# A change to a kernel

A Trainium2 kernel in raw Bass. Each change is traced through the code before it is run; then its result is given, and at the end why.

## The inputs

From the reference program:

~~~python
D_MODEL = 2048
BATCH = 1
SEQ = 512
DEPTH = 1
PLE_DIM = 256
ATT_HEADS = 16
ATT_HD = 64
ATT_W = ATT_HEADS * ATT_HD
ROT_DIM = ATT_HD // 4
ROPE_THETA = 500000.0
DILATION_CFG = ((128, 1), (512, 4), (2048, 16))
HG_HEADS = 8
HG_DK = 128
HG_DV = 128
HG_W = HG_HEADS * HG_DV
HG_F = HG_HEADS * HG_DK
HG_CHUNK = 64
MIX_W = ATT_W + HG_W
SPLITS = (ATT_W, ATT_W, ATT_W, ATT_W,
          HG_F, HG_F, HG_F, HG_W, HG_W)
IN_W = sum(SPLITS)
SPLIT_IDX = [int(i) for i in np.cumsum(SPLITS)[:-1]]
EPS = 1e-6
NEG = -1e30
DEPTH_2 = 2
HEAD_DIM = 128
RET_HEADS = 6
RET_W = RET_HEADS * HEAD_DIM
RET_CHUNK = 128
DIFF_HEADS = 4
DIFF_QK = HEAD_DIM // 2
DIFF_W = DIFF_HEADS * HEAD_DIM
Q_BLOCK = 128
LRU_W = 768
LRU_BLOCKS = 8
LRU_BW = LRU_W // LRU_BLOCKS
CONV_W = 4
LRU_C = 8.0
D_MIX = RET_W + DIFF_W + LRU_W
SPLIT_SIZES = (RET_W, RET_W, RET_W, RET_W,
               DIFF_W, DIFF_W, DIFF_W, DIFF_W,
               LRU_W, LRU_W)
D_IN = sum(SPLIT_SIZES)
def setup_inputs(seed=0):
    out = dict(first_inputs(seed))
    for name, value in second_inputs(seed + 1).items():
        if name != "x":
            out[name + "_2"] = value
    return out
def setup_inputs(seed=0):
    import zlib
    import numpy as np
    out = dict(_drawn_inputs(seed))
    spreads = {}
    factors = {'lb_fwd': 8.0,
     'lb_bwd': 8.0,
     'diff_lambda_k1_2': 2.853,
     'diff_subln_g_2': 3.597,
     'lru_ba_2': 64.0,
     'lru_bx_2': 63.673,
     'lru_conv_b_2': 3.939}
    for name, (base, spread) in spreads.items():
        noise = np.random.default_rng([zlib.crc32(name.encode()), seed]).standard_normal(out[name].shape)
        drawn = base * np.exp(spread * noise) if base else spread * noise
        out[name] = __import__('jax').numpy.asarray(drawn.astype(out[name].dtype))
    for name, factor in factors.items():
        out[name] = (out[name] * factor).astype(out[name].dtype)
    return out
~~~

## The kernel

This version passes the check below. Parts that the changes do not touch are left out, as marked.

~~~python
import math
from contextlib import ExitStack
import numpy as np
import concourse.bass as bass
from concourse import mybir
F32 = mybir.dt.float32
F32R = mybir.dt.float32r
U8 = mybir.dt.uint8
I32 = mybir.dt.int32
ACT = mybir.ActivationFunctionType
ALU = mybir.AluOpType
AX = mybir.AxisListType
P = 128
S = 512
D = 2048
KT = D // P
EPS = 1e-6
NEG = -1e30
ROWS = 36
E_ROW = 16
X_ROW = 14
PRIMED = 1
POOL_LAST = 10
GATE_MIN = -42.0
REUSE_SIGNALS = ("hav_done", "hg_done", "cmp_free", "dia_free", "att_done", "sm_done", "p_ready", "av_done",
                 "ra_ready", "ret_done", "dpte", "dsm_done", "dif_done", "dpt_done", "dav_done", "rav_done", "scan_done",
                 "gate_read", "sq_used")
ATT_W, ATT_HD = 1024, 64
HG_HEADS = 8
PAIRS = 8
LAYERS = 2
RET_HEADS, DIF_HEADS, LRU_TILES = 6, 4, 6
CHUNK_DECAY = [math.exp(128 * math.log1p(-2.0 ** (-5.0 - h))) for h in range(RET_HEADS)]
LRU_BW = 96
T_PP, T_HGG, T_HG, T_ATT, T_OUT, T_PG, T_L2 = 0, 2, 10, 42, 74, 91, 109
R_DV, R_LX, R_RET, R_DIF, R_LG, R_OUT, PER_LAYER = 0, 5, 11, 35, 48, 53, 70
NT = T_L2 + LAYERS * PER_LAYER
PASS, PIECES, AGAIN = 5, 16, 4
OUT_FULL, OUT_CLOSE = 12, 12
PG_FULL, PG_CLOSE = 8, 13
HALF = S // 2
REGIONS = (T_OUT + OUT_CLOSE, T_PG + PG_CLOSE) + tuple(T_L2 + l * PER_LAYER + R_OUT + OUT_CLOSE for l in range(LAYERS))
PASS_TILES = tuple((a, min(a + 2 * PASS, NT)) for a in REGIONS)
KEPT = tuple(range(AGAIN, PIECES)) + tuple(range(AGAIN))
USES = tuple(range(PIECES)) + tuple(range(AGAIN, PIECES + AGAIN)) + tuple(range(20, 36)) + tuple(range(24, 40))
USES_EACH = len(USES)
def slot_of(s):
    return (4, 0, 8, 4, 0, 8, 4, 0, 8, 4)[s // 4] + s % 4
SQ_OUT, SQ_PG, SQ_L2, SQ_OUT2, SQ_LAYER = 16, 28, 36, 52, 28
ORDERS = (tuple(range(KT)), (4, 5, 6, 7, 8, 9, 10, 11, 0, 1, 2, 3, 12, 13, 14, 15), tuple(range(KT)))
def in_pass(t):
    return isinstance(t, int) and any(a <= t < b for a, b in PASS_TILES)
def pass_count(t):
    return sum(min(max(t - a, 0), b - a) // 2 for a, b in PASS_TILES) + 1
G_PRE, G_POST, G_PLE, G_HG, LBF, LBB = 0, 16, 32, 48, 49, 65
PAR1 = 81
G2_PRE, G2_POST, G2_SUB, CONV_W, CONV_B, BA, BX, LAM = 0, 16, 32, 33, 57, 63, 69, 75
PAR2 = 81
C_INV, C_EPS, C_LAM = 0, 3, 4
CST = 8
X_TILE, X_JOIN = 0, LRU_TILES
def lru_sources(b):
    m, kind = divmod(b, 3)
    tile, join = X_TILE + 3 * m, X_JOIN + 2 * m
    return ((tile, tile, tile, join), (join, join + 1), (join + 1, tile + 2, tile + 2, tile + 2))[kind]
def lru_features(s):
    if s < X_JOIN:
        return np.arange(P * s, P * s + P)
    m, n = divmod(s - X_JOIN, 2)
    return np.r_[P * (3 * m + n + 1):P * (3 * m + n + 1) + 64, P * (3 * m + n) + 64:P * (3 * m + n) + P]
# ... lines 71 to 76 stand in the diff
THREE = {p: divmod(p // 4 * 3 + p % 4, 4) for p in range(16) if p % 4 < 3}
LAST_PAIR = dict(scores={0: 0, 2: 1, 6: 2, 10: 3}, softmax={1: 0, 4: 1, 8: 2, 12: 3})
class Tile:
    def __init__(self, c, *terms):
        self.c, self.terms = c, terms
    def plus(self, n):
        return Tile(self.c + n, *self.terms)
    def times(self, k, add=0):
        v = self.c * k + add
        for m, i in self.terms:
            v = i * (m * k) + v
        return v
    def pair(self):
        v = self.c // 2
        for m, i in self.terms:
            v = i * (m // 2) + v
        return v
    @property
    def odd(self):
        return self.c % 2
def build(nc, wt, xT, pT, pos1, pos2, par1, par2, dlam, gw, cst, idn, masks, bias, dec, cmask, out):
    ctx = ExitStack()
    with ctx:
        sems = {}
        def sb(name, shape, dt=F32):
            return ctx.enter_context(nc.sbuf_tensor(name, shape, dt))
        def sem(name):
            if name not in sems:
                sems[name] = ctx.enter_context(nc.semaphore(name))
            return sems[name]
        tabs = nc.dram_tensor("rope_tables", [6, P, S], F32, kind="Internal").ap()
        e_dram = nc.dram_tensor("e_scratch", [KT, P, S], F32, kind="Internal").ap()
        RAW = sb("w_raw", [P, 2, KT * P])
        WH = sb("w_high", [P, KT, P], F32R)
        WL = sb("w_low", [P, KT, P], F32R)
        UH = sb("u_high", [P, KT, S], F32R)
        UL = sb("u_low", [P, KT, S], F32R)
        MIX = sb("mixed", [P, KT, S])
        W = sb("work", [P, ROWS, S])
        work_at = nc.sbuf_base - ROWS * S * 4
        XV = nc.alloc_sbuf_tensor_at("out_weights", [P, 8, S], F32R, offset=work_at + X_ROW * S * 4)
        XW = nc.alloc_sbuf_tensor_at("pass_weights", [P, 16, S], F32R, offset=work_at + E_ROW * S * 4)
        QKH = nc.alloc_sbuf_tensor_at("heads_high", [P, 2, S], F32R, offset=work_at + 22 * S * 4)
        QKL = sb("heads_low", [P, 2, S], F32R)
        MSK = sb("level_masks", [P, 8, P], U8)
        ONES = sb("ones", [P, P])
        IDN = sb("identity", [P, P])
        PR1 = sb("params_1", [P, PAR1])
        PR2 = sb("params_2", [P, LAYERS, PAR2])
        LB = sb("lower_bounds", [P, 4, 8])
        DL = sb("lambda_vectors", [P, LAYERS * 4, 64])
        CS = sb("constants", [P, CST])
        SM = sb("small", [P, 64])
        HN = sb("head_norm", [P, 8])
        TK = sb("token_norm", [P, 24])
        DG = sb("token_scale", [P, 2 * P])
        VX = sb("values_spread", [P, 2, 16, 64])
        PRIME = sb("prime", [1, len(REUSE_SIGNALS) + 1])
        Z = [ctx.enter_context(nc.psum_tensor(f"z{i}", [P, S], F32)) for i in range(2)]
        SC = [ctx.enter_context(nc.psum_tensor(f"scores{i}", [P, S], F32)) for i in range(2)]
        TP = [ctx.enter_context(nc.psum_tensor(f"turned{i}", [P, S], F32)) for i in range(2)]
        OB = ctx.enter_context(nc.psum_tensor("o_bank", [P, S], F32))
        VB = ctx.enter_context(nc.psum_tensor("v_bank", [P, S], F32))
        def row(r, n=1):
            return W[:, r, :] if n == 1 else W[:, r:r + n, :]
        def view(r, off, dims):
            a = W[:]
            return bass.AP(a.tensor, r * S + off, [a.ap[0]] + dims)
        H = 0
        E = E_ROW
        SQ0, SQ1, ACC, RSTD = 32, 33, 34, 35
        ANG, COS, SIN = {1: 8, 2: 29, 3: 29}, {1: 12, 2: 33, 3: 33}, {1: 13, 2: 34, 3: 34}
        FB, FF, Q, VT, QB, KF, QF, KB, TT, HVN, AT = 0, 1, 2, 3, 4, 5, 6, 7, 8, 10, 11
        HSQ, HRO, HTMP, KS, SG, SE = 15, 16, 17, 19, 20, 21
        KFT, KBT = 12, 13
        SF = {1: KFT * S + 3 * P, 2: 14 * S, 3: 14 * S + P}
        SBW = {2: KBT * S + 3 * P, 1: 14 * S + 2 * P, 0: 14 * S + 3 * P}
        TOTAL = 504
        AC = HTMP
        KM = {1: 22, 2: 18, 3: 26, 4: 22, 5: 18}
# ... lines 157 to 159 left out
        SMR, PRB, VN, PT = 0, 2, 4, 5
        PTB, VTB = 4, 12
        CTR, STR, CTD, STD, CM, DEC = 29, 30, 31, 32, 33, 34
# ... lines 163 to 167 left out
        SPARE = {2: SC[0], 3: SC[1]}
# ... lines 169 to 175 left out
        PASS_BANK = ((SC[0], SC[1]), (TP[0], VB))
        BACK = (Z[0], Z[1])
        BACK_PG = ((SC[0], SC[1], Z[0], Z[1]), (TP[0], VB, Z[0], Z[1]))
# ... lines 179 to 186 left out
        OUT_BANK = SC[0]
# ... lines 188 to 277 left out
        def _(pe):
# ... lines 279 to 356 left out
                    for q in range(0 if s else ahead, 4):
                        quarter(t.plus(2 + s), q, spare=None if s else OUT_BANK, freed=ahead + 1 if ahead and (s, q) == (0, ahead) else 1)
            def third_ahead(t, n):
                pe.wait_ge(sem("sm_done"), PRIMED + 8 * PAIRS)
                for q in range(n):
                    quarter(t.plus(2), q, spare=OUT_BANK, done="third_used")
            def sum_rows(src, bank, wait, done):
                pe.wait_ge(*wait)
                pe.matmul(bank[:], ONES[:], src, start=True, stop=True).then_inc(sem(done), 1)
            def turn_v(src, wait, done, bank=TP[0]):
                pe.wait_ge(*wait)
                for c in range(4):
                    mm = pe.transpose(bank[:, c * P:(c + 1) * P], src[:, c * P:(c + 1) * P], IDN[:])
                mm.then_inc(sem(done), 1)
            def small_level(j, n, bank, slot):
                if n == 0:
                    pe.wait_ge(sem("qk_ready"), j * 4 + 1)
                else:
                    pe.wait_ge(sem("cf_ready"), j * ROUNDS + n)
                    pe.wait_ge(sem("cb_ready"), j * ROUNDS + n)
                for x in range(0, S, 32):
                    o, at = x % P, slot * P + x // P * 32
                    kk = row(KM[n] if n else KS)[:, x:x + 32]
                    qq = row(QM[n] if n else Q)[:, x:x + 32]
                    mm = pe.matmul(bank[o:o + 32, at:at + 32], kk, qq, start=True, stop=True)
                return mm
            def half_level(j, n):
                pe.wait_ge(sem("qk_ready"), j * 4 + n - 4)
                h = 1 << (n - 1)
                for x in range(0, S, 2 * h):
                    o = x % P
                    pe.matmul(VB[o:o + h, x + h:x + 2 * h], row(KF)[:, x:x + h], row(QF)[:, x + h:x + 2 * h],
                              start=True, stop=True)
                    mm = pe.matmul(VB[o + h:o + 2 * h, x:x + h], row(KB)[:, x + h:x + 2 * h], row(QB)[:, x:x + h],
                                   start=True, stop=True)
                return mm
            def hg_work(j, p):
                if p == 1:
                    turn_v(row(VT), (sem("z_free"), j * 4 + (T_HG + 4 - T_HGG)), "hv_turned")
                    for n in range(3):
                        mm = small_level(j, n, SC[0], n)
                    mm.then_inc(sem("lv_done"), 1)
                if p == 5:
                    pe.wait_ge(sem("cmp_free"), PRIMED + j * 2)
                    for n in range(3, 6):
                        small_level(j, n, SC[1], n - 3)
                    pe.wait_ge(sem("dia_free"), PRIMED + j)
                    half_level(j, 6).then_inc(sem("lv_done"), 1)
                if p == 7:
                    half_level(j, 7).then_inc(sem("lv_done"), 1)
                if p == 9:
                    pe.wait_ge(sem("qk_ready"), j * 4 + 4)
                    pe.wait_ge(sem("hvn_ready"), j + 1)
                    pe.wait_ge(sem("hg_done"), PRIMED + j)
                    for c in range(3):
                        t, u = slice(c * P, (c + 1) * P), slice((c + 1) * P, (c + 2) * P)
                        pe.transpose(TP[0][:, t], row(KF)[:, t], IDN[:])
                        mm = pe.transpose(TP[1][:, t], row(KB)[:, u], IDN[:])
                    mm.then_inc(sem("hk_turned"), 1)
                if p == 10:
                    pe.wait_ge(sem("hk_ready"), j + 1)
                    pe.wait_ge(sem("cmp_free"), PRIMED + j * 2 + 2)
                    for c, (bank, at) in enumerate(((SC[0], 0), (SC[0], 2 * P), (SC[1], 0))):
                        d = 3 - c
                        pe.matmul(bank[:, at:at + P], row(KFT)[:, c * P:(c + 1) * P], row(HVN)[:, c * P:(c + 1) * P],
                                  start=True, stop=True)
                        mm = pe.matmul(bank[:, at + P:at + 2 * P], row(KBT)[:, (d - 1) * P:d * P], row(HVN)[:, d * P:(d + 1) * P],
                                       start=True, stop=True)
                    mm.then_inc(sem("hkv_done"), 1)
                if p == 12:
                    pe.wait_ge(sem("at_ready"), j + 1)
                    pe.wait_ge(sem("hst_ready"), j + 1)
                    pe.wait_ge(sem("hg_done"), PRIMED + j)
                    for c in range(4):
                        t = slice(c * P, (c + 1) * P)
                        pe.matmul(OB[:, t], row(AT)[:, t], row(HVN)[:, t], start=True, stop=False)
                        if c:
                            mm = pe.matmul(OB[:, t], row(QF)[:, t], view(0, SF[c], [[1, P]]), start=False, stop=(c == 3))
                        if c < 3:
                            mm = pe.matmul(OB[:, t], row(QB)[:, t], view(0, SBW[c], [[1, P]]), start=False, stop=True)
# ... lines 437 to 446 stand in the diff
                        if n == 0:
                            pe.wait_ge(sem("sm_done"), PRIMED + j * 8 + max(2 * a + hd - 1, 0))
                        mm = head_scores(n, hd, a, S)
                        if n == 2:
                            mm.then_inc(sem("s_done"), 1)
            def att_values(j):
                pe.wait_ge(sem("vx_ready"), j * 16 + 16)
                pe.wait_ge(sem("p_ready"), PRIMED + j * 8 + 8)
                pe.wait_ge(sem("att_done"), PRIMED + j)
                for kb in range(16):
                    k = slice(32 * kb, 32 * kb + 32)
                    for g in range(4):
                        rows = slice(32 * g, 32 * g + 32)
                        for hd in range(2):
                            mm = pe.matmul(ATT_BANKS[g][64 * hd:64 * hd + 64, 0:P].rearrange("p (a t) -> p a t", a=4),
                                           VX[rows, hd, kb, :], W[rows, PTB + 4 * hd:PTB + 4 * hd + 4, k],
                                           start=(kb == 0), stop=(kb == 15))
                mm.then_inc(sem("av_done"), 1)
            def att_work(j, p, late=None, at=ATT_POINTS):
                if p == 0:
                    pe.wait_ge(sem("qt_ready"), j + 1)
                if p in at["scores"]:
                    att_scores(j, at["scores"][p])
                if late is not None and p == (1 if at is LAST_PAIR else 0):
                    att_values(late)
                if p == 15 and at is LAST_PAIR:
                    att_values(j)
            def ret_work(j, p, b):
                if p == 1:
                    pe.wait_ge(sem("gate_read"), PRIMED + j * 2)
                if p == 0:
                    l, h = divmod(j, RET_HEADS)
                    turn_v(row(VTA), (sem("z_free"), T_L2 + l * PER_LAYER + R_RET + 4 * h + 3 - T_HGG), "rv_turned")
                if p == 1:
                    pe.wait_ge(sem("rqt_ready"), j + 1)
                    pe.wait_ge(sem("ret_done"), PRIMED + j)
                    for c in range(3):
                        mm = pe.transpose(TP[1][:, c * P:(c + 1) * P], row(KTR)[:, c * P:(c + 1) * P], IDN[:])
                    mm.then_inc(sem("rk_turned"), 1)
                    pe.wait_ge(sem("ra_ready"), PRIMED + j)
                    for c in range(4):
                        t = slice(c * P, (c + 1) * P)
                        mm = pe.matmul(SC[0][:, t], row(KTR)[:, t], row(QT)[:, t], start=True, stop=True)
                    mm.then_inc(sem("rs_done"), 1)
                if p == 3:
                    pe.wait_ge(sem("rvn_ready"), j + 1)
                    pe.wait_ge(sem("rkt_ready"), j + 1)
                    for c in range(3):
                        t = slice(c * P, (c + 1) * P)
                        mm = pe.matmul(SC[1][:, t], row(RKT)[:, t], row(VN)[:, t], start=True, stop=True)
                    mm.then_inc(sem("kv_done"), 1)
                if p == 6:
                    pe.wait_ge(sem("ra_ready"), PRIMED + j + 1)
                    pe.wait_ge(sem("state_ready"), j + 1)
                    pe.wait_ge(sem("ret_done"), PRIMED + j)
                    for c in range(4):
                        t = slice(c * P, (c + 1) * P)
                        mm = pe.matmul(OB[:, t], row(RA)[:, t], row(VN)[:, t], start=True, stop=(c == 0))
                        if c:
                            mm = pe.matmul(OB[:, t], row(QT)[:, t], row(RST)[:, (c - 1) * P:c * P], start=False, stop=True)
                    mm.then_inc(sem("rav_done"), 1)
                if p == 8:
                    turn_v(row(NRO), (sem("ro_scaled"), j + 1), "ro_turned", TP[1])
                if p == 9:
                    pe.wait_ge(sem("ra_ready"), PRIMED + j + 1)
                    pe.wait_ge(sem("state_ready"), j + 1)
                    for g in range(2):
                        sources = lru_sources(b)
                        w = P // len(sources)
                        for n, s in enumerate(sources):
                            mm = pe.matmul(SC[g][n * w:n * w + w], view(GW, (g * LRU_TILES + b) * P + n * w, [[1, w]]),
                                           row(XC + s if s < X_JOIN else XJ + s - X_JOIN), start=True, stop=True)
                        mm.then_inc(sem("gate_done"), 1)
            def dif_scores(j, a):
# ... lines 521 to 529 stand in the diff
                e = j % DIF_HEADS * P
                if a == 0:
                    pe.wait_ge(sem("z_free"), T_L2 + j // DIF_HEADS * PER_LAYER + PASS - T_HGG)
                    pe.wait_ge(sem("dif_done"), PRIMED + j)
                pe.wait_ge(sem("dpte"), PRIMED + j * 4 + a + 1)
                for c in range(a + 1):
                    mm = pe.matmul(OB[:, a * P:(a + 1) * P], row(PT)[:, c * P:(c + 1) * P],
                                   VD[:, c, e:e + P], start=(c == 0), stop=(c == a))
                mm.then_inc(sem("dav_done"), 1)
            def dif_turn(j, a):
                pe.wait_ge(sem("dp_ready"), j * 4 + a + 1)
                pe.wait_ge(sem("dpte"), PRIMED + j * 4 + a)
                for c in range(a + 1):
                    mm = pe.transpose(TP[0][:, c * P:(c + 1) * P], row(PRB)[:, c * P:(c + 1) * P], IDN[:])
                mm.then_inc(sem("dpt_done"), 1)
            def dif_turn_back(j):
                turn_v(row(NRO), (sem("do_scaled"), j + 1), "do_turned", TP[1])
            def dif_work(j, p, late=None):
# ... lines 548 to 555 stand in the diff
                    dif_values(j, at["values"][p])
                if late is not None and p in at["turn_late"]:
                    dif_turn(late, at["turn_late"][p])
                if p in at["turn"]:
                    dif_turn(j, at["turn"][p])
                if late is not None and p == at["back"]:
                    dif_turn_back(late)
            WORK = {"hg": hg_work, "att": att_work, "ret": ret_work, "dif": dif_work}
            def step(t, work=None, j=None, between={}, quarters=QUARTERS, **kw):
                for p in range(16):
                    if t is not None and p in quarters:
                        s, q = quarters[p]
                        quarter(t.plus(s), q)
                    if work is not None:
                        WORK[work](j, p, **kw)
                    if p in between:
                        between[p]()
            pe.wait_ge(sem("p_split"), 2)
            for m in range(KT):
                t, n = divmod(m, 8)
                tokens = m if m < 4 else m - 12 if m >= 12 else None
                ready = 4 * t + n // 2 + (2 if m in (0, 12) else 1)
                starts = m in (0, 12) or tokens is None and n % 2 == 0
                if starts:
                    pe.wait_ge(sem("h_ready"), ready)
                if m >= 2:
                    pe.wait_ge(sem("e_out"), m - 1)
                def product(w, x, k, start=False, stop=False):
                    if tokens is None:
                        return pe.matmul(Z[m % 2][:], w[:, 2 * n + k, :], x[:, k, :], start=start, stop=stop)
                    c = 8 * t + 4 * k
                    return pe.matmul(Z[m % 2][:], x[:, k, tokens * P:(tokens + 1) * P],
                                     w[:, c:c + 4, :].rearrange("p k c -> p (k c)"), start=start, stop=stop)
                for k in range(2):
                    product(WH, PH, k, start=(k == 0))
                    product(WH, PL, k)
                if starts:
                    pe.wait_ge(sem("l_ready"), ready)
                for k in range(2):
                    mm = product(WL, PH, k, stop=(k == 1))
                mm.then_inc(*((sem("e_made"), 1) if m < KT - 1 else (sem("w_free"), 8)))
            for m in range(8):
                for q in range(4):
                    quarter(Tile(T_HGG + m), q, 0 if m == 0 else None, SPARE.get(m), 4 if m in (4, 5) else 2)
                if m == 2:
                    pe.wait_ge(sem("consts"), 16)
                    pe.wait_ge(sem("ones_set"), 1)
                    sum_rows(row(ACC), OB, (sem("sq_used"), PRIMED + 16), "ss_done")
            step(Tile(T_HG))
            with pe.Fori(1, HG_HEADS) as i:
                step(Tile(T_HG, (4, i)), work="hg", j=i - 1)
            step(Tile(T_ATT), work="hg", j=HG_HEADS - 1)
            step(Tile(T_ATT + 4), work="att", j=0, between={7: lambda: pe.wait_ge(sem("hg_done"), PRIMED + HG_HEADS)})
            with pe.Fori(2, PAIRS) as i:
                step(Tile(T_ATT, (4, i)), work="att", j=i - 1, late=i - 2)
            def last_pair(p):
                pair_step(Tile(T_OUT), p - 1, 1)
                if p == 14:
                    third_ahead(Tile(T_OUT), 2)
            step(None, work="att", j=PAIRS - 1, late=PAIRS - 2, at=LAST_PAIR, between={p: lambda p=p: last_pair(p) for p in range(1, 16)})
            pair_step(Tile(T_OUT), 15, 1)
            third_tiles(Tile(T_OUT), 2)
            def tiles_in_pairs(t, a, b):
                with pe.Fori(a // 2, b // 2) as i:
                    for s in range(2):
                        for q in range(4):
                            quarter(Tile(t + s, (2, i)), q)
            def norm_points(r, h, pg=False):
                n, t = 2 * r + h, REGIONS[r]
                if pg:
                    return {7 + 3 * h: lambda: root_row(n),
                            8 + 3 * h: lambda: turn_back(n, (sem("pg_prod"), 14 + 2 * h), h, (0, 12), BACK_PG[h])}
                return {4: lambda: root_row(n),
                        (5 if h else 6): lambda: turn_back(n, (sem("z_free"), t - T_HGG + (5 if h else 2)), h, (12,), BACK)}
            def close(r, n, pg=False):
                one_pass(r, 0, REGIONS[r] - 2, between={4: lambda: token_sums(n, OB, "sums_done")})
                one_pass(r, 1, REGIONS[r], between=norm_points(r, 0, pg))
            tiles_in_pairs(T_OUT, 4, OUT_FULL)
            close(0, SQ_OUT + OUT_FULL)
            one_pass(0, 2, T_PG - 3, 0, ORDERS[0], between=norm_points(0, 1))
# ... lines 636 to 688 left out
        def _(act):
# ... lines 690 to 761 left out
            def att_work(j, p, late=None, at=ATT_POINTS):
                if p in at["softmax"]:
                    a = at["softmax"][p]
                    for hd in range(2):
                        u = 2 * a + hd
                        act.wait_ge(sem("sm_done"), PRIMED + j * 8 + u + 1)
                        act.wait_ge(sem("p_ready"), PRIMED + j * 8 + max(u - 1, 0))
                        act.activation(row(PRB + hd), row(SMR + hd), ACT.Exp, bias=SM[:, hd:hd + 1], scale=-1.0,
                                       accum_out=SM[:, 2 + hd:3 + hd]).then_inc(sem("exp_done"), 1)
# ... lines 771 to 775 left out
            def ret_work(j, p, load=None, b=None, cl=None):
                if p == 9:
                    if cl is not None:
                        act.wait_ge(sem("cl_ready"), cl)
                    for g in range(2):
                        act.wait_ge(sem("gate_done"), j * 2 + g + 1)
                        act.wait_ge(sem("scan_done"), PRIMED + j)
                        act.activation(row(LR + g), SC[g][:], ACT.Exp, bias=SM[:, 32 + 6 * g + b:33 + 6 * g + b],
# ... lines 784 to 817 left out
            def dif_work(j, p, late=None):
                at = FIRST_HEAD if late is None else GROUPED
                if p in at["softmax"]:
                    a = at["softmax"][p]
                    w = (a + 1) * P
                    for hd in range(2):
                        u = 2 * a + hd
                        act.wait_ge(sem("dsm_done"), PRIMED + j * 8 + u + 1)
                        act.wait_ge(sem("dpt_done"), PRIMED + j * 4 + a)
                        act.activation(row(PRB + hd)[:, 0:w], row(SMR + hd)[:, 0:w], ACT.Exp, bias=SM[:, hd:hd + 1],
                                       scale=-1.0, accum_out=SM[:, 2 + hd:3 + hd]).then_inc(sem("dexp_done"), 1)
# ... lines 829 to 835 left out
            def step(t, gate=None, gates=None, hg=None, work=None, j=None, apart=False, between={}, behind={}, quarters=QUARTERS, **kw):
                for p in range(16):
                    s, q = quarters.get(p, (None, None))
# ... lines 839 to 870 left out
            def passing(r, at, work={}):
                for n in sorted(set(at) | set(work)):
                    if n in at:
                        split(r, at[n])
                    for w in work.get(n, ()):
# ... lines 876 to 881 left out
            def after_region(r, work={}):
                for q in range(4):
                    high(Tile(REGIONS[r] + 2 * PASS - 1), q, USES_EACH * r + 3 * PIECES + 5 + q, "pass_used")
                    for w in work.get(q, ()):
# ... lines 886 to 972 left out
            for m in range(KT):
# ... lines 974 to 978 left out
                for q in e_next.get(m, ()):
# ... lines 980 to 1101 left out
            for r in range(4, 12):
                work = slots.get(r, {1: lambda: gate_square(r - 1)})
# ... lines 1104 to 1118 left out
            for l in range(LAYERS):
# ... lines 1120 to 1151 left out
                act.dma_start(row(CM), cmask).then_inc(sem("tab3_loaded"), 16)
# ... lines 1153 to 1222 left out
        def _(v):
            def wait_apart(name, value):
                value = value if isinstance(value, int) else v.to_reg(value)
                v.wait_ge(sem("ones_set"), 1)
                v.wait_ge(sem(name), value)
# ... lines 1228 to 1325 left out
            def hg_work(j, p):
                if p <= 1:
                    products(j, p + 1)
                if p == 2:
                    v.wait_ge(sem("lv_done"), j * 3 + 1)
                    merge(SC[0], (0, 1, 2))
# ... lines 1332 to 1334 left out
                if p == 5:
                    products(j, 6)
                    merge(SC[1], (3, 4, 5))
# ... lines 1338 to 1346 left out
                if p == 10:
                    v.wait_ge(sem("hkv_done"), j + 1)
                    v.tensor_copy(view(0, SF[1], [[S, 2], [1, P]]), SC[0][:, 0:2 * P].rearrange("p (a t) -> p a t", a=2))
                    for c, bank, at in ((1, SC[0], 2 * P), (2, SC[1], 0)):
# ... lines 1351 to 1373 left out
            def att_work(j, p, late=None, at=ATT_POINTS):
                if p in at["scores"]:
                    a = at["scores"][p]
                    for hd in range(2):
                        u = 2 * a + hd
                        wait_apart("s_done", j * 8 + u + 1)
                        v.tensor_tensor_reduce(row(SMR + hd), SC[hd][:], row(BIAS + a), -1.0, 3.0e38, ALU.add, ALU.min,
                                               SM[:, hd:hd + 1]).then_inc(sem("sm_done"), 1)
                if p in at["softmax"]:
                    a = at["softmax"][p]
                    v.wait_ge(sem("exp_done"), j * 8 + 2 * a + 2)
                    v.reciprocal(SM[:, 4:6], SM[:, 2:4])
                    v.drain()
                    for hd in range(2):
                        v.tensor_scalar(row(PRB + hd), row(PRB + hd), SM[:, 4 + hd:5 + hd], None, ALU.mult)
                    v.drain()
                    if a == 0:
                        v.wait_ge(sem("av_done"), PRIMED + j)
                    for hd in range(2):
                        v.transpose(row(PTB + 4 * hd + a), row(PRB + hd)).then_inc(sem("p_ready"), 1)
                    if a == 0:
                        v.transpose(row(VTB), row(VTA)).then_inc(sem("vt_ready"), 1)
                if late is not None and p == 1:
                    att_out(late)
                if p == 15 and at is LAST_PAIR:
                    att_out(j)
            def lru_work(j, p, b):
                I_, R_, TB, M2 = row(LI), row(LR), row(LTB), MIX[:, 10 + b, :]
                if p == 9:
                    v.wait_ge(sem("gate_read"), PRIMED + j * 2 + 2)
                    v.tensor_scalar(view(LR, 0, [[1, 2 * S]]), view(LR, 0, [[1, 2 * S]]), 1.0, None, ALU.add)
                    v.drain()
                    v.reciprocal(R_, R_).then_inc(sem("r_ready"), 1)
                    v.reciprocal(I_, I_)
                if p == 10:
                    v.tensor_tensor(I_, I_, row(XC + b), ALU.mult)
                    v.tensor_scalar(TB, R_, SM[:, 50 + b:51 + b], None, ALU.mult)
                if p == 11:
                    v.wait_ge(sem("a_ready"), j * 2 + 2)
                    v.tensor_scalar(R_, TB, -1.0 / 5040, None, ALU.mult)
                    for f in (720, 120, 24, 6, 2, 1):
                        v.drain()
                        v.scalar_tensor_tensor(out=R_, in0=R_, scalar=-1.0 / f, in1=TB, op0=ALU.add, op1=ALU.mult)
                if p == 12:
                    v.tensor_scalar(M2, M2, -1.0, 1.0, ALU.mult, ALU.add)
                    v.tensor_scalar(TB.bitcast(I32), TB, -0.25, None, ALU.is_gt)
                    v.drain()
                    v.copy_predicated(M2, TB.bitcast(I32), R_)
                    v.drain()
                    v.tensor_scalar(M2, M2, 1e-19, None, ALU.max).then_inc(sem("m2_ready"), 1)
                if p == 14:
                    v.wait_ge(sem("mult_ready"), j + 1)
                    v.tensor_tensor(I_, I_, M2, ALU.mult)
                    v.drain()
                    v.tensor_tensor_scan(M2, row(LA), I_, 0.0, ALU.mult, ALU.add).then_inc(sem("scan_done"), 1)
            def ret_work(j, p, m=None):
                lru_work(j, p, m)
                if p == 1:
                    v.wait_ge(sem("rs_done"), j + 1)
                    v.tensor_tensor(row(RA).rearrange("p (c t) -> p c t", c=4), SC[0][:].rearrange("p (c t) -> p c t", c=4),
                                    view(DEC, D_MASK, [[0, 4], [1, P]]), ALU.mult).then_inc(sem("ra_ready"), 1)
                if p == 3:
                    v.wait_ge(sem("kv_done"), j + 1)
                    i = v.tensor_copy(row(RST)[:, 0:P], SC[1][:, 0:P])
                    for c in (1, 2):
                        v.drain()
                        i = v.scalar_tensor_tensor(out=row(RST)[:, c * P:(c + 1) * P], in0=row(RST)[:, (c - 1) * P:c * P],
                                                   scalar=CHUNK_DECAY[j % RET_HEADS], in1=SC[1][:, c * P:(c + 1) * P],
                                                   op0=ALU.mult, op1=ALU.add)
                    i.then_inc(sem("state_ready"), 1)
                if p == 6:
                    scale_head(NRO, (sem("rro_ready"), j + 1), "ro_scaled")
                if p == 8:
                    v.wait_ge(sem("ro_turned"), j + 1)
                    v.tensor_tensor(MIX[:, m, :], TP[1][:], MIX[:, m, :], ALU.mult).then_inc(sem("ret_done"), 1)
            def dif_out(j, m):
                v.wait_ge(sem("do_turned"), j + 1)
                v.scalar_tensor_tensor(out=MIX[:, m, :], in0=TP[1][:], scalar=SM[:, 61:62], in1=MIX[:, m, :],
                                       op0=ALU.mult, op1=ALU.mult).then_inc(sem("dif_done"), 1)
            def dif_work(j, p, m=None, late=None):
                at = GROUPED
                if p in at["scores"]:
# ... lines 1456 to 1463 stand in the diff
                    w = (a + 1) * P
                    v.wait_ge(sem("dexp_done"), j * 8 + 2 * a + 2)
                    v.reciprocal(SM[:, 4:6], SM[:, 2:4])
                    v.drain()
                    v.tensor_tensor(SM[:, 6:7], SM[:, 5:6], SM[:, 60:61], ALU.mult)
                    v.tensor_scalar(row(PRB)[:, 0:w], row(PRB)[:, 0:w], SM[:, 4:5], None, ALU.mult)
                    v.drain()
                    v.scalar_tensor_tensor(out=row(PRB)[:, 0:w], in0=row(PRB + 1)[:, 0:w], scalar=SM[:, 6:7],
                                           in1=row(PRB)[:, 0:w], op0=ALU.mult, op1=ALU.add).then_inc(sem("dp_ready"), 1)
                if late is not None and p == at["last"]:
                    scale_head(NRO, (sem("dro_ready"), late + 1), "do_scaled")
                if late is not None and p == at["dif_out"]:
                    dif_out(late, m - 1)
            WORK = {"hg": hg_work, "att": att_work, "ret": ret_work, "dif": dif_work}
            def step(t, rot=None, scales=None, gate=None, hg=None, work=None, j=None, lru=None, take=None, ret=None, fin=None, open_gate=False, between={},
                     ends=(3, 7, 11), gate_tile_at=3, gate_taken_at=None, take_at=13, **kw):
                for p in range(16):
                    s, q = divmod(p, 4)
                    if rot is not None and p in ends:
                        n = ends.index(p)
                        if n < 2:
                            rotated(t.plus(n), (QN, KN)[n], *rot, scales[n])
                        else:
                            rstd_mul(t.plus(2), row(VTA))
                    if hg is not None:
                        if p in (3, 7, 11):
                            rstd_mul(t.plus(s), row(SG))
                            v.drain()
                            v.tensor_scalar(row(SE), row(SG), GATE_MIN, None, ALU.max).then_inc(sem("sg_bounded"), 1)
                        if p == 15:
                            rstd_mul(t.plus(3), row(VT))
                    if p == gate_taken_at:
                        rstd_mul(t.plus(gate_tile_at), row(RW))
                        bounded()
                    if work is not None:
                        v.drain()
                        WORK[work](j, p, **kw)
                    if p in between:
                        between[p]()
                    if lru is not None and p in (7, 11, 15):
                        s = p // 4 - 1
                        lru_gate(t.plus(s), lru + s, s + 1)
                    if hg is not None and p in (4, 8, 12):
                        v.wait_ge(sem("sg_exp"), hg * 3 + p // 4)
                        if p == 12:
                            v.tensor_tensor(row(Q), row(SG), row(SE), ALU.mult)
                        else:
                            d = 0 if p == 4 else 2
                            v.tensor_scalar(row(FF if p == 4 else FB), row(SE), LB[:, d + 1, :][:, hg_col(hg)],
                                            LB[:, d, :][:, hg_col(hg)], ALU.mult, ALU.add)
                    if hg is not None and p == 14:
                        hg_prepare(j if work == "hg" else None)
                    if take is not None and p == take_at:
                        take_heads(take)
                    if ret is not None and p == 13:
                        take_retention(ret)
                    if fin is not None and p == 1:
                        v.wait_ge(sem("gexp"), fin + 1)
                        v.tensor_tensor(MIX[:, fin, :], row(RW), row(TM), ALU.mult)
                        v.drain()
                    if gate is not None and p == 15:
                        if open_gate:
                            rstd_mul(t.plus(3), row(RW))
                            bounded()
                        else:
                            if gate_taken_at is None:
                                rstd_mul(t.plus(gate_tile_at), row(RW))
                                bounded()
                            gate_product(gate[0], MIX[:, gate[1], :])
            def hg_col(i):
                return slice(i, i + 1) if isinstance(i, int) else bass.ds(i, 1)
            def lru_gate(t, n, b):
                rstd_mul(t, row(RW))
                bounded()
                lru_product(n, b)
            def lru_product(n, b):
                gate_product(n, row(RW))
                v.tensor_tensor(MIX[:, 10 + b, :], MIX[:, 10 + b, :], row(RW), ALU.mult).then_inc(sem("lru_done"), 1)
            def lru_conv(m, l):
                v.drain()
# ... lines 1544 to 1727 left out
            for m in range(8):
                gate_tile(Tile(T_HGG + m), m, MIX[:, m, :], SPARE.get(m))
# ... lines 1730 to 1944 left out
        both = []
# ... lines 1946 to 1974 left out
~~~

## The check

Each version is built for the chip and then run in the instruction-level simulator with its race detector on. The run must end, and the outputs must be finite and agree with the reference within bounds. A version can fail by a data race, a semaphore race, a deadlock, NaN or inf, wrong values, a read of memory that it has not written, or a refusal by the build. The simulator fills memory that was never written with NaN and refuses most reads of bytes that still belong to an earlier tile. The race detector takes semaphore waits and drains, with what follows from them, as order. Queue order serves between TensorE's matmuls and transposes, except in the row-tile case below; on another engine it does not order a compute instruction's write after an earlier compute instruction's read, whatever the distance. It also counts as data races, when nothing orders them, two engines on one PSUM bank and 32-partition quadrant, reads included; two matmuls from different row tiles of one tiling mode into one bank and quadrant; and two Pool instructions in which different Q7 cores both read or both write the same 16 partitions, the cores being counted from each operand's start partition. A wait on an engine's compute instruction covers its earlier compute instructions. Most reads of SBUF or PSUM bytes last written under another tensor's name are refused, padding included.

## Change 1, to the kernel above

~~~diff
--- before.py
+++ after.py
@@ -71,6 +71,7 @@
 ROUNDS = 5
 GROUPED = dict(scores={0: 0, 4: 1, 8: 2, 12: 3}, softmax={1: 0, 5: 1, 9: 2, 13: 3}, turn={4: 0, 8: 1, 12: 2},
                values={8: 0, 12: 1}, turn_late={1: 3}, values_late={0: 2, 4: 3}, last=4, back=6, out=5, dif_out=6)
+DIF_GROUPS, DIF_AT = {0: (0, 1), 8: (2,), 12: (3,)}, (0, P, 0, 0)
 FIRST_HEAD = {**GROUPED, "turn": {6: 0, 8: 1, 12: 2}}
 ATT_POINTS = dict(scores={0: 0, 4: 1, 8: 2, 12: 3}, softmax={1: 0, 5: 1, 9: 2, 13: 3})
 QUARTERS = {p: divmod(p, 4) for p in range(16)}
@@ -437,10 +438,10 @@
                     mm.then_inc(sem("hav_done"), 1)
                 if p == 14:
                     turn_v(row(HTMP), (sem("ho_scaled"), j + 1), "ho_turned", TP[1])
-            def head_scores(n, hd, a, w):
+            def head_scores(n, hd, a, w, at=0):
                 o = slice(64 * hd, 64 * hd + 64)
                 q, k = ((QKH, QKH), (QKH, QKL), (QKL, QKH))[n]
-                return pe.matmul(SC[hd][:, 0:w], q[o, 0, a * P:(a + 1) * P], k[o, 1, 0:w], start=(n == 0), stop=(n == 2))
+                return pe.matmul(SC[hd][:, at:at + w], q[o, 0, a * P:(a + 1) * P], k[o, 1, 0:w], start=(n == 0), stop=(n == 2))
             def att_scores(j, a):
                 for n in range(3):
                     for hd in range(2):
@@ -521,9 +522,9 @@
                 w = (a + 1) * P
                 for n in range(3):
                     for hd in range(2):
-                        if n == 0:
+                        if n == 0 and a != 1:
                             pe.wait_ge(sem("dsm_done"), PRIMED + j * 8 + max(2 * a + hd - 1, 0))
-                        mm = head_scores(n, hd, a, w)
+                        mm = head_scores(n, hd, a, w, DIF_AT[a])
                         if n == 2:
                             mm.then_inc(sem("ds_done"), 1)
             def dif_values(j, a):
@@ -548,8 +549,8 @@
                 at = FIRST_HEAD if late is None else GROUPED
                 if p == 0:
                     pe.wait_ge(sem("dqt_ready"), j + 1)
-                if p in at["scores"]:
-                    dif_scores(j, at["scores"][p])
+                for a in DIF_GROUPS.get(p, ()):
+                    dif_scores(j, a)
                 if late is not None and p in at["values_late"]:
                     dif_values(late, at["values_late"][p])
                 if p in at["values"]:
@@ -1456,8 +1457,8 @@
                     a = at["scores"][p]
                     w = (a + 1) * P
                     for hd in range(2):
-                        wait_apart("ds_done", j * 8 + 2 * a + hd + 1)
-                        v.tensor_tensor_reduce(row(SMR + hd)[:, 0:w], SC[hd][:, 0:w], row(CM)[:, S - w:S], -1.0, 3.0e38,
+                        wait_apart("ds_done", j * 8 + max(2 * a, 2) + hd + 1)
+                        v.tensor_tensor_reduce(row(SMR + hd)[:, 0:w], SC[hd][:, DIF_AT[a]:DIF_AT[a] + w], row(CM)[:, S - w:S], -1.0, 3.0e38,
                                                ALU.add, ALU.min, SM[:, hd:hd + 1]).then_inc(sem("dsm_done"), 1)
                 if p in at["softmax"]:
                     a = at["softmax"][p]
~~~

### Trace

1. The diff, hunk by hunk.
 - Constants: `DIF_GROUPS = {0: (0, 1), 8: (2,), 12: (3,)}` and `DIF_AT = (0, P, 0, 0)` are added.
 - TensorE `head_scores`: a column offset `at=0`, so the output is `SC[hd][:, at:at + w]`.
 - TensorE `dif_scores`: the `dsm_done` wait is dropped for a=1, and `DIF_AT[a]` is passed.
 - TensorE `dif_work`: scores are issued from `DIF_GROUPS`, so a=1 moves from p=4 to p=0.
 - VectorE `dif_work`: the `ds_done` threshold becomes `j * 8 + max(2 * a, 2) + hd + 1`, and the read becomes `SC[hd][:, DIF_AT[a]:DIF_AT[a] + w]`.

2. Names and shapes. `P = 128` stands at the top of the file, above line 71. Widths are 128, 256, 384 and 512 for a=0..3. The ranges are 0:128, 128:384, 0:384 and 0:512, each inside one 512-column fp32 bank. `k[o, 1, 0:w]` is w wide, which matches `at:at + w`. `att_scores` calls `head_scores(n, hd, a, S)`, gets at=0 and is unchanged. Every TensorE trip issues a=0, 1, 2, 3 once, so `ds_done` still rises by 8 per head.

3. `ds_done` by hand for j=0. The order in `dif_scores` is n outer and hd inner, with the increment at n=2. a=0 gives values 1 (hd 0) and 2 (hd 1), a=1 gives 3 and 4, a=2 gives 5 and 6, a=3 gives 7 and 8. VectorE waits are a=0: 3, 4; a=1: 3, 4; a=2: 5, 6; a=3: 7, 8. For j=3 these are 24 more, with a last value of 32. No wait exceeds the value its head produces, and only TensorE is shown incrementing.

4. Can VectorE read a=0 out of `SC[0]` while TensorE is still writing a=1 into the same bank? The old threshold 1 would have allowed it. The new threshold 3 is the completion of the a=1, n=2, hd=0 matmul, the last of the group into `SC[0]`. Matmuls complete in program order, per the Trainium skill's TensorE page. For `SC[1]` the threshold 4 is the a=1, n=2, hd=1 matmul. After that, `SC` is next written by the scores at p=8 in the printed code. The bank conflict at p=0 is closed by `max(2 * a, 2)`.

5. Does the a=1 group damage the finished a=0 sums in the same bank? Its first matmul has `start=(n == 0)`, which clears the written bits over the 2 KiB bank. The Trainium skill's PSUM page says that only bits are cleared, not data. The a=0 group has already had its n=2 matmul for that hd, and no more are added to columns 0:128. a=1 writes 128:384, disjoint from it. Two open groups would be the trouble, and the issue order `for a in DIF_GROUPS...` finishes all six matmuls of a=0 first. The data of a=0 survives.

6. Row tiles. hd=0 uses partitions 0:64 and writes `SC[0]`; hd=1 uses 64:128 and writes `SC[1]`. Within one bank both a=0 and a=1 come from the same row tile, so queue order serves.

7. The removed wait. For a=1 it was `dsm_done` at PRIMED + 8j + 1 (hd 0) and + 2 (hd 1), protecting a=0's scores from being overwritten at columns 0:w. The columns no longer overlap. Does a=1 need another guard against the previous head's reads of 0:512? a=0 runs just before it and waits PRIMED + 8j for both hd (`max(2 * a + hd - 1, 0)` is 0 in both). That covers head j-1's a=3 reductions, its increments 7 and 8. For j=0 the prime value meets it, and a=0 occupies the same bank as a=1, so any earlier user such as the gate products must already be ordered before a=0. The hand-over lines between retention and this head are partly left out.

8. The a=2 scores at p=8 wait PRIMED + 8j + 3 and + 4. VectorE increments `dsm_done` as a=0: 1, 2; a=1: 3, 4. Value 3 means that the a=1 read of `SC[0]` is finished, and being later in the in-order counter, a=0's as well. The overwrite of 0:384 is therefore ordered behind both reads. a=3 waits 5 and 6, the a=2 reads.

9. Did later TensorE work lean on the dropped wait? Between p=4 and p=8 stand `dif_turn(j, 0)`, `dif_values(late, 3)`, `dif_turn_back(late)` and the quarters. The turn waits `dp_ready` j*4+1, which comes after VectorE's softmax of a=0 and is stronger than `dsm_done` 2. It also waits `dpte` for `TP[0]`. The values wait `dpte`, the turn back waits `do_scaled`, and `dif_values(j, 0)` waits `dif_done`. Each carries its own guard.

10. Operands moved earlier: a=1 now reads `QKH`/`QKL` at p=0, columns up to 256. `pe.wait_ge(sem("dqt_ready"), j + 1)` precedes it in the same p. No other wait on those rows exists for any a in the printed code, so one signal covers them all; its producer is left out. Overwriting for the next head could only be affected by reads made later, and these are made sooner.

11. `SMR`, `SM` and ScalarE. VectorE's a=1 reduction at p=4 overwrites `row(SMR + hd)` and `SM[:, hd:hd + 1]`, which ScalarE's a=0 exp reads. VectorE's own softmax at p=1 waits `dexp_done` j*8+2 first. For the next head, p=13 waits j*8+8. Neither depends on the matmul schedule.

12. Deadlock? VectorE at p=0 now needs `ds_done` 8j+3. TensorE issues that at p=0 behind only `dqt_ready` and `dsm_done` PRIMED + 8j, both from earlier steps, before reaching `values_late` or `turn_late`. VectorE at p=4 finds 3 and 4 already met. TensorE at p=8 needs the p=4 reductions, as before. There is no cycle in j=0, a middle head or the last.

13. Legality: the reduction still reads one PSUM tensor plus `CM` in SBUF, fp32, with offset 128*4 = 512 bytes aligned. The mask slice `S - w:S` depends on w only and stays matched with the 256 columns of a=1.

14. Forecast. The riskiest new access is VectorE's a=0 read of `SC[hd]` beside the a=1 matmuls in the same bank; the `max(2 * a, 2)` threshold closes it. What remains is the hidden code around the region and layer boundaries. The change should pass.

Verdict before the run: it passes the check (chance of passing: 92 in 100).

### Result

The version passed the check. It also gave the right result on a Trainium2 chip.

## Why change 1 passed

A near version failed with a data race:

~~~text
PsumBankConflict: PSUM bank conflict (core 0): DVE READ(scores0) and the earlier PE WRITE(scores0) both use PSUM bank 2, partitions 0-31, and nothing orders them: the earlier instruction is PE instruction #9607 and engine DVE is only synchronized with PE instructions through #9601.
Prior Instruction I-7932 :  PE Matmult out=[dt.float32@scores0_set+128:[[512, 128], [1, 256]]] in=[dt.float32r@heads_high_51_set+512:[[1024, 64], [1, 256]], dt.float32r@heads_low_set+128:[[1024, 64], [1, 128]]] start_tensor_calc=False stop_tensor_calc=True tile_size=(64, 128) tile_position=(0, 0)  update:S[ds_done]++1
[cut]
~~~

From that version to this one:

~~~diff
--- before.py
+++ after.py
@@ -1458,5 +1458,5 @@
                     w = (a + 1) * P
                     for hd in range(2):
-                        wait_apart("ds_done", j * 8 + 2 * a + hd + 1)
+                        wait_apart("ds_done", j * 8 + max(2 * a, 2) + hd + 1)
                         v.tensor_tensor_reduce(row(SMR + hd)[:, 0:w], SC[hd][:, DIF_AT[a]:DIF_AT[a] + w], row(CM)[:, S - w:S], -1.0, 3.0e38,
                                                ALU.add, ALU.min, SM[:, hd:hd + 1]).then_inc(sem("dsm_done"), 1)
~~~

The risky spot is p=0. `DIF_GROUPS` now issues a=0 and a=1 together, so `SC[hd]` receives the a=1 matmuls at columns 128:384 while VectorE is due to read 0:128 of the same bank. `max(2 * a, 2)` makes the a=0 reads wait for `ds_done` 8j+3 and 8j+4, the a=1, n=2 matmuls for hd 0 and hd 1.

The near version waited for 8j+1 at hd 0, the a=0, n=2 matmul. Six matmuls later comes the a=1, n=2 one for the same hd. The message shows this distance: synchronized through #9601, conflict with #9607, a 256-wide write at offset 128 of scores0. The two accesses share no columns. The rule that decides is the bank-and-quadrant rule, in the message, the check and the Trainium skill's PSUM page.

In the kernel before the change, a=1 was issued at p=4 behind `dsm_done`, after the a=0 reduction. Here that wait is gone, and the larger threshold replaces it. The finished a=0 sums survive the start flag of a=1, which clears written bits, not data. The a=2 scores still wait for `dsm_done` 8j+3 and 8j+4 past `PRIMED`, after the reads of a=0 and a=1.

The trace in hindsight. Step 4 decided it: thresholds 3 and 4 are the last a=1 matmuls into `SC[0]` and `SC[1]`. Step 5 rightly kept the a=0 data alive, and steps 7 and 8 covered the removed wait and the next overwrite.

Step 12 is false in "behind only `dqt_ready` and `dsm_done` PRIMED + 8j": `step` calls `quarter` before the head's work whenever p is in `quarters`, and its waits are left out. Its "both from earlier steps" is a guess for `dqt_ready`, whose producer is not printed.

Step 7's hand-over from retention and step 10's producer of `QKH` and `QKL` also rested on left-out lines. The pass settles those doubts for the simulator, and the chip run gave the right result.

To carry over. When matmul groups for one PSUM bank and 32-partition quadrant are batched ahead of their reader, check that the first read waits for the last group's final matmul into that bank and quadrant, even where the columns are disjoint.
